# A change to a kernel

A Trainium2 kernel in Tile. Each change is traced through the code before it is run; then its result is given, and at the end why.

## The inputs

From the reference program:

~~~python
D_MODEL = 2048
BATCH = 1
SEQ = 256
DEPTH = 2
HEAD_DIM = 128
MIX_WIDTH = 2048
Q_BLOCK = 128
ROPE_THETA = 10000.0
EPS = 1e-6
MASKED = -1e30
FORCED = 1e9
NSA_HEADS = 8
NSA_KV_GROUPS = 2
NSA_CMP_LEN = 32
NSA_CMP_STRIDE = 16
NSA_CMP_HIDDEN = 256
NSA_SEL_LEN = 64
NSA_SEL_TOPN = 16
NSA_WINDOW = 512
DIFF_HEADS = 4
DIFF_QK_DIM = 64
DIFF_V_DIM = 128
DSA_HEADS = 12
DSA_KV_HEADS = 4
IDX_HEADS = 16
IDX_DIM = 64
DSA_TOPK_MAX = 256
MEM_HEADS = 4
MEM_LEN = 256
EVEN_SPLITS = (
    NSA_HEADS * HEAD_DIM,
    6 * NSA_KV_GROUPS * HEAD_DIM,
    NSA_HEADS * 3,
    NSA_HEADS * HEAD_DIM,
    DIFF_HEADS * 2 * DIFF_QK_DIM,
    DIFF_HEADS * 2 * DIFF_QK_DIM,
    DIFF_HEADS * DIFF_V_DIM,
    DIFF_HEADS * DIFF_V_DIM,
    MEM_HEADS * HEAD_DIM,
    MEM_HEADS * HEAD_DIM,
)
EVEN_IN = sum(EVEN_SPLITS)
ODD_IN = sum(ODD_SPLITS)
DEPTH_2 = 1
POOL_WIDTH = 1024
POOL_WINDOWS = (2, 4, 8, 16)
POOL_GROUPS = len(POOL_WINDOWS)
POOL_GROUP = POOL_WIDTH // POOL_GROUPS
def setup_inputs(seed=0):
    out = dict(first_inputs(seed))
    for name, value in second_inputs(seed + 1).items():
        if name != "x":
            out[name + "_2"] = value
    return out
def setup_inputs(seed=0):
    import zlib
    import numpy as np
    out = dict(_drawn_inputs(seed))
    spreads = {}
    factors = {'norm_gain': 3.049,
     'mem_norm_gain': 8.0,
     'mem_qk_gain': 8.0,
     'nsa_qk_gain': 8.0,
     'diff_qk_gain': 5.539,
     'diff_lambda': 7.103,
     'diff_subln_gain': 6.381,
     'dsa_qk_gain': 8.0,
     'g_mix_2': 4.806,
     'g_cross_2': 8.0,
     'g_mem_2': 8.0,
     'g_ffn_2': 64.0,
     'g_final_2': 7.839}
    for name, (base, spread) in spreads.items():
        noise = np.random.default_rng([zlib.crc32(name.encode()), seed]).standard_normal(out[name].shape)
        drawn = base * np.exp(spread * noise) if base else spread * noise
        out[name] = __import__('jax').numpy.asarray(drawn.astype(out[name].dtype))
    for name, factor in factors.items():
        out[name] = (out[name] * factor).astype(out[name].dtype)
    return out
~~~

## The kernel

This version passes the check below. Parts that the changes do not touch are left out, as marked.

~~~python
from collections import deque
from contextlib import ExitStack
import numpy as np
import concourse.bass as bass
import concourse.tile as tile
from concourse import mybir
from concourse._compat import with_exitstack
F32 = mybir.dt.float32
F32R = mybir.dt.float32r
BF = mybir.dt.bfloat16
I32 = mybir.dt.int32
U32 = mybir.dt.uint32
AF = mybir.ActivationFunctionType
OP = mybir.AluOpType
AX = mybir.AxisListType
# ... lines 16 to 18 left out
D = 2048
# ... lines 20 to 22 left out
NG, NGM0, MG, GMIX, GCROSS, GMEM, GFFN = 0, 1, 2, 3, 4, 5, 6
# ... lines 24 to 35 left out
def _constants():
    c = np.zeros((128, C_TOT), np.float32)
    def put(name, a):
        o, w = C_OFF[name]
        a = np.asarray(a, np.float32)
        a = a.reshape(a.shape[0], -1)
        c[:a.shape[0], o:o + w] = a
    put("ident", np.eye(128))
    for dim, nm in ((128, "128"), (64, "64")):
# ... lines 45 to 48 left out
        cs = np.concatenate([np.cos(ang), np.cos(ang)], 1).reshape(2, 128, dim).transpose(1, 0, 2)
        sn = np.concatenate([-np.sin(ang), np.sin(ang)], 1).reshape(2, 128, dim).transpose(1, 0, 2)
# ... lines 51 to 59 left out
    put("cmpmask", np.where(ok, 0.0, NEG).reshape(2, 128, 15).transpose(1, 0, 2))
# ... lines 61 to 66 left out
    put("fold", fold.reshape(128, 30))
# ... lines 68 to 70 left out
    put("dmul", n.reshape(2, 128, 256).transpose(1, 0, 2))
# ... lines 72 to 80 left out
    put("pool", pool.reshape(2, 128, 4, 256).transpose(1, 2, 0, 3))
    return c
class Piece:
    def __init__(self, gen):
        self.gen, self.wait, self.turn = gen, (), 0
        self.done, self.value = False, None
    def ready(self):
        return all(p.done for p in self.wait)
class Flow:
    WINDOW = 4
    def __init__(self):
        self.side = deque()
        self.turn = 0
        self.rate = 2
    def add(self, gen):
        p = Piece(gen)
        self.side.append(p)
        return p
    def pump(self, n=None):
        ready = []
        for p in self.side:
            if p.ready():
                ready.append(p)
# ... lines 104 to 106 left out
        for p in ready[:self.rate if n is None else n]:
# ... lines 108 to 115 left out
    def need(self, *pieces):
        while not all(p.done for p in pieces):
            assert self.pump(), "side work waits for work that is not there"
        return pieces[0].value if len(pieces) == 1 else [p.value for p in pieces]
    def finish(self):
        while self.side:
            assert self.pump(), "side work waits for work that is not there"
@with_exitstack
def stack_kernel(ctx: ExitStack, tc: tile.TileContext, io, upto=99, dbg=None):
    nc = tc.nc
# ... lines 126 to 132 stand in the diff
    ident = cp.tile([128, 128], F32, name="ident")
    nc.sync.dma_start(ident, io["consts"][:, :128])
    cst = lc.tile([128, C_OFF["dmul"][0] - 128], F32, name="cst")
    nc.sync.dma_start(cst, io["consts"][:, 128:C_OFF["dmul"][0]])
    def con(name, p=128):
        o, w = C_OFF[name]
        return cst[:p, o - 128:o - 128 + w]
    identb = lc.tile([128, 128], BF, name="identb")
    nc.vector.tensor_copy(identb, ident)
    causb = lc.tile([128, 128], BF, name="causb")
    nc.vector.tensor_copy(causb, con("causal"))
    gp = cp.tile([128, 7, KT], F32, name="gp")
    nc.sync.dma_start(gp, io["gains_p"])
    ones = lc.tile([128, 1], F32, name="ones")
    nc.gpsimd.memset(ones, 1.0)
    half_neg = cp.tile([128, 8], F32, name="half_neg")
    nc.gpsimd.memset(half_neg, -0.5)
    mg = lc.tile([128, 4], F32, name="mg")
    nc.sync.dma_start(mg, io["mem_gain_p"])
    mgain = lc.tile([128, 2], F32, name="mgain")
    for i in range(2):
        nc.vector.tensor_tensor(mgain[:, i:i + 1], mg[:, 2 * i:2 * i + 1], mg[:, 2 * i + 1:2 * i + 2],
# ... lines 155 to 178 stand in the diff
        nc.gpsimd.tensor_scalar(u[:p, :n], ss, inv_n, EPS, op0=OP.mult, op1=OP.add)
        nc.gpsimd.tensor_tensor(out, u[:p, :n], half_neg[:p, :n], op=OP.pow)
    def split_T(t, src, gain):
        if gain is None:
            nc.scalar.activation(t[:, 0, :], src, AF.Copy)
            nc.vector.tensor_tensor(t[:, 1, :], src, t[:, 0, :].bitcast(F32), op=OP.subtract)
        else:
            nc.scalar.activation(t[:, 0, :], src, AF.Copy, scale=gain)
            nc.vector.scalar_tensor_tensor(t[:, 1, :], src, gain, t[:, 0, :].bitcast(F32),
                                           op0=OP.mult, op1=OP.subtract)
    def row_scale(A, tot, bank):
        A.rstd = sp.tile([128, 2], F32, name="rstd", bufs=3)
        power_rstd(A.rstd, tot, 1.0 / D)
        pt = bank()
        for tb in range(2):
            nc.tensor.transpose(pt[:, tb * 128:(tb + 1) * 128],
                                A.rstd[:, tb:tb + 1].to_broadcast([128, 128]), ident)
# ... lines 196 to 208 stand in the diff
    def chunk_in(A, row, bank):
        c = len(A.T) // 4
        for kk in range(2):
            pt = bank(4)
            for j in range(2):
                for tb in range(2):
                    w = (2 * kk + j) * 128
                    nc.tensor.transpose(pt[:, 2 * j + tb, :], row[tb][:, w:w + 128], ident)
# ... lines 217 to 219 left out
        for tb in range(2):
            junk = sp.tile([128, 512], BF, name="junk", bufs=1)
            nc.scalar.activation(junk, row[tb], AF.Square, accum_out=A.ss[:, tb, c:c + 1])
        if c == 3:
            tot = sp.tile([128, 2], F32, name="xtot", bufs=2)
            nc.vector.tensor_reduce(tot, A.ss, axis=AX.X, op=OP.add)
            row_scale(A, tot, bank)
    def proj_N(blks, T, psum, order=None):
        P = [psum.tile([128, 512], F32, name="pp") for _ in range(2)]
        order = order or range(len(blks))
        for i, b in enumerate(order):
            hi, lo = split_block(blks[b])
            for part in range(2):
                for j in range(2):
                    h = T[2 * b + j]
                    w = slice(j * 512, (j + 1) * 512)
                    for tb in range(2):
                        t = slice(tb * 128, (tb + 1) * 128)
                        if part == 0:
                            mm(P[tb], h[:, 0, t], hi[:, w], i == 0 and j == 0, False)
                            mm(P[tb], h[:, 1, t], hi[:, w], False, False)
                        else:
                            mm(P[tb], h[:, 0, t], lo[:, w], False, i == len(blks) - 1 and j == 1)
            fl.pump()
        return P
    def proj_T(blks, T, psum, order=None):
        P = [psum.tile([128, 512], F32, name="pp").rearrange("p (j t) -> p j t", j=2) for _ in range(2)]
        order = order or range(len(blks))
        for i, b in enumerate(order):
            hi, lo = split_block(blks[b])
            for part in range(2):
                for j in range(2):
                    h = T[2 * b + j]
                    for c in range(4):
                        w = slice(j * 512 + c * 128, j * 512 + (c + 1) * 128)
                        o = P[c // 2][:, c % 2, :]
                        if part == 0:
                            mm(o, hi[:, w], h[:, 0, :], i == 0 and j == 0 and c % 2 == 0, False)
                            mm(o, hi[:, w], h[:, 1, :], False, False)
                        else:
                            mm(o, lo[:, w], h[:, 0, :], False, i == len(blks) - 1 and j == 1 and c % 2 == 1)
            fl.pump()
        return P
    def proj_small(src, n, hT, bank):
        hi, lo = [], []
# ... lines 265 to 267 left out
        while k < KT:
            m = min(per, KT - k)
            hi, lo = split_block(src[:, k * n:(k + m) * n])
            for j in range(m):
                w = slice(j * n, (j + 1) * n)
                mm(P, hi[:, w], hT[k][:, 0, :], k == 0, False)
                mm(P, hi[:, w], hT[k][:, 1, :], False, False)
                mm(P, lo[:, w], hT[k][:, 0, :], False, k == KT - 1)
                k += 1
        return P
    def blocks(name, c):
# ... lines 279 to 285 stand in the diff
        def bank(n=None):
            t = sd.tile([128, 512], F32, name="sd")
            return t if n is None else t.rearrange("p (a b) -> p a b", a=n)
        main = {"raw", "dv", "zr", "th", "xc", "xT", "vs", "vw", "kTs", "kTw", "rows", "rawT"}
        def t2(name):
            if name in main:
                return ap.tile([128, 512], F32, name=name, tag="t2m", bufs=12)
            return ap.tile([128, 512], F32, name=name, tag="t2s", bufs=12)
        def t4(name):
            return ap.tile([128, 1024], F32, name=name, tag="t4", bufs=8)
        def t2p(name):
            return t2(name).rearrange("p (j t) -> p j t", j=2)
        def evac_N(P, rstd, name="raw"):
            out = []
            for tb in range(2):
                r = t2(name)
                nc.scalar.activation(r, P[tb], AF.Copy, scale=rstd[:, tb:tb + 1])
                out.append(r)
            return out
        def head_rms(raw, nh, dim):
            ss = lc.tile([128, 8], F32, name="hss", bufs=4)
            for h in range(nh):
                junk = sp.tile([128, 512], BF, name="junk", bufs=1)
                nc.scalar.activation(junk[:, :dim], raw[:, h, :], AF.Square, accum_out=ss[:, h:h + 1])
            r = lc.tile([128, 8], F32, name="hr", bufs=4)
            power_rstd(r[:, :nh], ss[:, :nh], 1.0 / dim)
            return r
        def rope(out, raw, cg, sg, nh, dim):
            p = raw.shape[0]
# ... lines 315 to 317 left out
            nc.gpsimd.tensor_tensor(t1, raw, cg[:, None, :].to_broadcast([p, nh, dim]), op=OP.mult)
            nc.vector.tensor_tensor(ta[:, :, :half], raw[:, :, half:],
                                    sg[:, None, :half].to_broadcast([p, nh, half]), op=OP.mult)
            nc.vector.tensor_tensor(ta[:, :, half:], raw[:, :, :half],
                                    sg[:, None, half:].to_broadcast([p, nh, half]), op=OP.mult)
            nc.gpsimd.tensor_tensor(out, t1, ta, op=OP.add)
        def gain_tables(cg, sg, cos, sin, gain, nt, dim):
            p = cos.shape[0]
            half = dim // 2
            g = gain[:p, None, :].to_broadcast([p, nt, dim])
# ... lines 328 to 330 left out
        def transpose4(dst, src, nt, scale=None):
            pt = bank(4)
            for h in range(nt):
                nc.tensor.transpose(pt[:, h, :], src[:, h * 128:(h + 1) * 128], ident)
            if scale is None:
                nc.scalar.activation(dst, pt[:, :nt, :], AF.Copy)
            else:
                nc.scalar.activation(dst, pt[:, :nt, :], AF.Copy, scale=scale)
        def softmax_rows(S, n, W, sc, mult=None):
            m = lc.tile([128, 2], F32, name="smm", bufs=4)
            nc.vector.tensor_reduce(m[:, :n], S[:, :n, :W], axis=AX.X, op=OP.max)
# ... lines 342 to 348 left out
            for j in range(n):
                s = sc if isinstance(sc, float) else sc[:, j:j + 1]
                if mult is None:
                    nc.scalar.activation(p[:, j, :W], S[:, j, :W], AF.Exp, bias=nb[:, j:j + 1], scale=s,
                                         accum_out=l[:, j:j + 1])
                else:
                    nc.scalar.activation(p[:, j, :W], S[:, j, :W], AF.Exp, bias=nb[:, j:j + 1], scale=s)
                    nc.vector.scalar_tensor_tensor(p[:, j, :W], p[:, j, :W], 1.0, mult, op0=OP.mult,
                                                   op1=OP.mult, accum_out=l[:, j:j + 1])
# ... lines 358 to 363 left out
        def prob_T(pT, p, n, nsb, tb):
            pt = bank(4)
            for j in range(n):
                for sb in range(nsb):
                    nc.tensor.transpose(pt[:, j * nsb + sb, :], p[:, j, sb * 128:(sb + 1) * 128], ident)
            nc.scalar.activation(pT[:, :n, :nsb, tb * 128:(tb + 1) * 128],
                                 pt[:, :n * nsb, :].rearrange("p (j s) t -> p j s t", j=n), AF.Copy)
        def g_attn_head(qs, ks, sc, masks, causal, mult=None):
            pT = t4("pT").rearrange("p (j s t) -> p j s t", j=2, s=2)
            for tb in range(2):
                W = 128 * (tb + 1) if causal else 256
                t = slice(tb * 128, (tb + 1) * 128)
# ... lines 376 to 398 left out
        def z_in(P, bc):
            out = []
            for c in range(2):
                z = t2p("zr")
                nc.vector.tensor_tensor(z, P[c], bc[:, None, :].to_broadcast([128, 2, 256]), op=OP.mult)
                th = t2p("th")
                nc.scalar.activation(th, z, AF.Tanh, scale=0.5)
                nc.vector.scalar_tensor_tensor(th, th, 1.0, z, op0=OP.add, op1=OP.mult)
                out.append(th)
            return out
        class Mixed:
            def __init__(self, *order):
# ... lines 411 to 417 stand in the diff
                return self.T[k]
            def add(self, ks, gen):
                p = fl.add(gen)
                for k in ks:
                    self.piece[k] = p
            def gate(self, k, th, o):
                def gen():
                    yield [o]
# ... lines 426 to 429 left out
        def out_proj(name, Y, src, dst, nxt):
            for c in range(4):
                row = []
                for tb in range(2):
                    t = t2("xc")
                    nc.sync.dma_start(t, src[:, tb, c * 512:(c + 1) * 512])
                    row.append(t)
                P = proj_N(blocks(name, c), Y, pp, Y.order)
# ... lines 438 to 440 left out
                if nxt is not None:
                    chunk_in(nxt, row, bank)
        def g_prep(raw, dst, nh, dim, cg=None, sg=None, q_scale=None, rows_scale=False, scale=None, nt=4, rot=None):
            for tb in range(2):
# ... lines 445 to 448 left out
                src = raw[tb]
                if rot:
                    rot(src, tb)
                if cg is not None or rows_scale:
                    src = t2("qro")
                    o3 = src[:, :nh * dim].rearrange("p (h d) -> p h d", h=nh)
                    if cg is not None:
                        rope(o3, r3, cg[:, tb, :], sg[:, tb, :], nh, dim)
                        r3 = o3
                    if rows_scale:
                        nc.gpsimd.tensor_tensor(o3, r3, r[:, :nh, None].to_broadcast([128, nh, dim]), op=OP.mult)
                yield
                yield
                transpose4(dst[:, :, tb * 128:(tb + 1) * 128], src, nt, scale=scale)
                yield
        def heads4(name):
            return t4(name).rearrange("p (h t) -> p h t", h=4)
        def mem_kv(layer, A):
            raw = evac_N(proj_N(blocks("w_mem", 2 * layer), A.T, pp), A.rstd)
            kT = heads4("mkT")
            pk = fl.add(g_prep(raw, kT, 4, 128, rows_scale=True, scale=mgain[:, layer:layer + 1]))
            P = proj_N(blocks("w_mem", 2 * layer + 1), A.T, pp)
            v = t4("mv").rearrange("p (s c) -> p s c", s=2)
            for tb in range(2):
                nc.scalar.activation(v[:, tb, :], P[tb], AF.Copy, scale=A.rstd[:, tb:tb + 1])
            return kT, v, pk
        def mem_q(blks, A, mem):
            raw = evac_N(proj_N(blks, A.T, pp), A.rstd)
# ... lines 477 to 481 left out
            kT, v, pk = mem
            def pair(hh):
                hs = (2 * hh, 2 * hh + 1)
                yield [pq, pk]
                pT = yield from g_attn_head([qT[:, h, :] for h in hs], [kT[:, h, :] for h in hs],
                                            lambda tb: qs[:, tb, hs[0]:hs[0] + 2], None, False)
                return (yield from g_attn_out(
                    pT, [(lambda sb, h=h: v[:, sb, h * 128:(h + 1) * 128]) for h in hs], False))
            return [fl.add(pair(hh)) for hh in range(2)]
        def load_T(src):
            xs = []
            for b in range(4):
                for u in range(2):
                    t = t2("xT")
                    nc.sync.dma_start(t, src[b, :, u * 512:(u + 1) * 512])
                    xs.append(t)
            return xs
        def from_T(A, xs):
            acc = None
            for t in xs:
# ... lines 502 to 504 left out
            for t in xs:
                sq = t2("sq")
                nc.gpsimd.tensor_tensor(sq, t, t, op=OP.mult)
                if acc is None:
# ... lines 509 to 516 left out
            tot = sp.tile([128, 2], F32, name="xtot", bufs=2)
            nc.vector.tensor_copy(tot, ps[:, :2])
            row_scale(A, tot, bank)
        def layer0(la, xdst, nxt):
            M, X = Acts(MG), Acts(NG)
# ... lines 522 to 535 left out
            rstd, rbc = X.rstd, X.bc
# ... lines 537 to 558 left out
            for i in range(2):
                junk = sp.tile([128, 512], BF, name="junk", bufs=1)
# ... lines 561 to 585 left out
            def compress(kv):
# ... lines 587 to 616 left out
                ss = lc.tile([128, 8], F32, name="hss", bufs=4)
                for g in range(2):
                    junk = sp.tile([128, 512], BF, name="junk", bufs=1)
# ... lines 620 to 831 left out
        def layer1(la, X, mem1, xsrc, xdst, nxt):
            rstd, rbc = X.rstd, X.bc
# ... lines 834 to 840 left out
            for o in (0, 128):
# ... lines 842 to 844 left out
                tabs.append((cg, sg))
            def W_(c):
                return blocks("w_odd", c)
            iqT, iP = [], []
            def index_q(c):
                raw = evac_N(proj_N(W_(c), X.T, pp), rstd)
                iqT.append(heads4("iqT"))
                iP.append(fl.add(g_prep(raw, iqT[c], 8, 64, c64, s64)))
# ... lines 853 to 855 left out
            def g_index_k(Pg):
                nc.vector.tensor_copy(ikT, Pg)
                yield
                for tb in range(2):
                    t = slice(tb * 128, (tb + 1) * 128)
                    pt = bank(4)
                    nc.tensor.transpose(pt[:, 0, :80], ikT[:, t], ident[:80, :80])
                    ik = la.tile([128, 80], F32, name="ik", bufs=2)
                    nc.scalar.activation(ik, pt[:, 0, :80], AF.Copy, scale=rstd[:, tb:tb + 1])
# ... lines 865 to 871 left out
                    nc.tensor.transpose(pt[:, 0, :], ro.rearrange("p a d -> p (a d)"), ident)
# ... lines 873 to 875 left out
            iP.append(fl.add(g_index_k(proj_small(io["w_ik"], 80, X.T, bank))))
            index_q(1)
            selb = la.tile([128, 2, 256], BF, name="selb")
            def g_index(tb):
                yield iP
                t = slice(tb * 128, (tb + 1) * 128)
                W = 128 * (tb + 1)
                acc = la.tile([128, 256], F32, name="acc", bufs=2)
                for hh in range(8):
                    Ss = []
                    for j in range(2):
                        S = bank(2)
                        pr = slice(64 * j, 64 * j + 64)
                        mm(S[:, 0, :W], iqT[hh // 4][pr, hh % 4, t], kiT[pr, :W], True, True)
                        Ss.append(S)
# ... lines 891 to 909 left out
            raw = evac_N(proj_N(W_(2), X.T, pp), rstd)
            sP = [fl.add(g_index(tb)) for tb in (1, 0)]
            kP = fl.add(g_prep(raw, kT, 4, 128, *tabs[1], rows_scale=True))
            v = evac_N(proj_N(W_(3), X.T, pp), rstd, "dv")
            qsc = la.tile([128, 2, 12], F32, name="nqs")
            qT, qP = [None] * 3, [None] * 3
            def dsa_q(c):
                raw = evac_N(proj_N(W_(4 + c), X.T, pp), rstd)
# ... lines 918 to 931 left out
            mos = mem_q(W_(10), X, mem1)
            os = []
            for c in range(3):
                dsa_q(c)
                os += [fl.add(g_dsa(2 * c + u)) for u in range(2)]
            zm = z_in(proj_T(W_(11), X.T, pp), rbc)
            for c in range(2):
                Y.gate(12 + 2 * c, zm[c], mos[c])
            for c in range(3):
                z = z_in(proj_T(W_(7 + c), X.T, pp), rbc)
# ... lines 942 to 955 stand in the diff
            nc.sync.dma_start(posi, io["pos"])
            posf = lc.tile([128, 2], F32, name="posf", bufs=1)
            nc.vector.tensor_copy(posf, posi)
            ang = lc.tile([128, 2, 16], F32, name="ang", bufs=1)
            for tb in range(2):
                nc.vector.tensor_scalar(ang[:, tb, :], con("inv"), posf[:, tb:tb + 1], None, op0=OP.mult)
            cs = ap2.tile([128, 2, 2, 16], F32, name="cs")
            for f, shift in ((0, 0.25), (1, 0.0)):
# ... lines 964 to 967 left out
                src = ang
                for cc in _two_pi():
                    nc.vector.scalar_tensor_tensor(rr, kk, -cc, src, op0=OP.mult, op1=OP.add)
                    src = rr
# ... lines 972 to 977 left out
            nc.sync.dma_start(dmul, io["consts"][:, o:o + 512].rearrange("p (t s) -> p t s", t=2))
            dmask = ap2.tile([128, 2, 256], BF, name="dmask")
            nc.vector.tensor_scalar(dmask, dmul, 0.0, NEG, op0=OP.is_equal, op1=OP.mult)
            psc = ap2.tile([128, 8], F32, name="psc")
            nc.sync.dma_start(psc, io["pool_scale"])
            Y = Mixed(4, 5, 6, 7, 0, 1, 2, 3)
            def part_rope(raw, tb):
# ... lines 985 to 987 left out
                cb = cs[:, tb, 0, None, :].to_broadcast([128, 4, 16])
                sb = cs[:, tb, 1, None, :].to_broadcast([128, 4, 16])
# ... lines 990 to 997 left out
            def W_(c):
                return blocks("w_in2", c)
            kT, qT, v = [None] * 2, [None] * 2, [None] * 2
            kP, qP = [None] * 2, [None] * 2
            def dil_k(c):
                raw = evac_N(proj_N(W_(4 + c), X.T, pp), rstd)
                kT[c] = heads4("dkT")
                kP[c] = fl.add(g_prep(raw, kT[c], 4, 128, rot=part_rope))
            def dil_q(c):
                raw = evac_N(proj_N(W_(2 + c), X.T, pp), rstd)
                qT[c] = heads4("nqT")
                qP[c] = fl.add(g_prep(raw, qT[c], 4, 128, rot=part_rope))
            def dil_v(c):
                v[c] = evac_N(proj_N(W_(6 + c), X.T, pp), rstd, "dv")
# ... lines 1012 to 1022 left out
            def pool_in(c):
                pv = evac_N(proj_N(W_(c), X.T, pp), rstd, "dv")
                return pv, raw_block(io["w_pool"][c])
            def g_pool(g, pv, wpl):
                bm = t2p("bm")
                o = C_OFF["pool"][0] + g * 512
                nc.sync.dma_start(bm, io["consts"][:, o:o + 512].rearrange("p (s t) -> p s t", s=2))
# ... lines 1030 to 1032 left out
                for ct in range(2):
                    w = slice(gg * 256 + ct * 128, gg * 256 + (ct + 1) * 128)
# ... lines 1035 to 1037 left out
                nc.scalar.activation(mx, ps, AF.Copy)
                yield
                py = bank(2)
                for et in range(2):
                    for ct in range(2):
                        q = (2 * gg + ct) * 256 + et * 128
                        mm(py[:, et, :], wpl[:, q:q + 128], mx[:, ct, :], et == 0 and ct == 0, et == 1 and ct == 1)
                yield
                for et in range(2):
                    Y.put(2 * g + et, py[:, et, :], psc[:, 2 * g + et:2 * g + et + 1])
# ... lines 1048 to 1051 left out
                for i in (2 * c, 2 * c + 1):
                    Y.add([8 + 2 * i, 9 + 2 * i], g_dil(i))
            for c in range(2):
                p = pool_in(c)
                for g in (2 * c, 2 * c + 1):
                    Y.add([2 * g, 2 * g + 1], g_pool(g, *p))
            out_proj("w_out2", Y, xsrc, xdst, X2)
            if upto == 2:
                return
# ... lines 1061 to 1067 stand in the diff
            for c in range(2):
                nc.vector.tensor_tensor(ckT[:, 2 * c:2 * c + 2, :], P[c],
                                        M2.bc[:, None, :].to_broadcast([128, 2, 256]), op=OP.mult)
            P = proj_T(blocks("w_cross", 2), X2.T, pp)
            for c in range(2):
                nc.vector.tensor_tensor(cqT[:, 2 * c:2 * c + 2, :], P[c],
                                        X2.bc[:, None, :].to_broadcast([128, 2, 256]), op=OP.mult)
            Y = Mixed(0, 1)
            def g_cross(hh):
# ... lines 1077 to 1088 left out
            P = proj_N(blocks("w_cross", 1), M2.T, pp)
            for tb in range(2):
                nc.scalar.activation(cv[:, tb, :], P[tb], AF.Copy, scale=M2.rstd[:, tb:tb + 1])
            cvP.done = True
            out_proj("w_co", Y, xdst, xsrc, nxt)
        def dump(src):
            for c in range(4):
                for tb in range(2):
                    t = t2("xc")
# ... lines 1098 to 1104 stand in the diff
            return dump(xd0)
        with tc.tile_pool(name="ap1", bufs=1) as ap1:
            layer1(ap1, X1, mem1, xd0, xd1, XM if upto > 1 else None)
        if upto == 1:
            return dump(xd1)
        with tc.tile_pool(name="ap2", bufs=1) as ap2:
            mixer(ap2, XM, xd1, xd0, XC if upto > 2 else None, XP if upto > 3 else None)
# ... lines 1112 to 1121 stand in the diff
        scr = C[:, 64:, :].rearrange("p a b -> p (a b)")
        pos = [0]
        def carve(n):
            pos[0] += n
            assert pos[0] <= 64 * 256
            return scr[:, pos[0] - n:pos[0]]
        iota = pk.tile([128, 128], F32, name="iota")
        o = C_OFF["iota128"][0]
        nc.sync.dma_start(iota, io["consts"][:, o:o + 128])
        sk = carve(256).rearrange("p (a k) -> p a k", a=2)
        nc.sync.dma_start(sk, io["sub_keys"])
        eT = pk.tile([128, 3, 256], F32, name="eT")
        with ExitStack() as pu_stack:
            pu = pu_stack.enter_context(tc.tile_pool(name="pu", bufs=4, space=PSUM))
            pg = pu_stack.enter_context(tc.tile_pool(name="pg", bufs=2, space=PSUM))
            pq = pu_stack.enter_context(tc.tile_pool(name="pq", bufs=2, space=PSUM))
            qT = []
            for c in range(4):
                P = proj_T(blocks("w_pq", c), hT, pu)
                for u in range(2):
                    q = carve(512).rearrange("p (j t) -> p j t", j=2)
                    nc.vector.tensor_tensor(q, P[u], rbc[:, None, :].to_broadcast([128, 2, 256]), op=OP.mult)
# ... lines 1144 to 1156 left out
            def top16(v, i, src, tmp):
                iu = i.bitcast(U32)
                nc.vector.max(out=v[:, 0:8], in_=src)
                nc.vector.max_index(out=iu[:, 0:8], in_max=v[:, 0:8], in_values=src)
                nc.vector.match_replace(out=tmp, in_to_replace=v[:, 0:8], in_values=src, imm_value=-3e38)
# ... lines 1162 to 1165 left out
            def topk_steps():
                n = 0
                for tb in range(2):
                    t = slice(tb * 128, (tb + 1) * 128)
                    for hg in range(2):
                        st = []
                        for a in range(2):
# ... lines 1173 to 1176 left out
                            nc.scalar.activation(s, ps, AF.Copy)
                            st.append(s)
                        n += 1
                        for h in range(4):
# ... lines 1181 to 1184 left out
                            nc.gpsimd.tensor_tensor(
                                cd.rearrange("p (i j) -> p i j", i=16),
                                v12[tb][0][:, hh, :, None].to_broadcast([128, 16, 16]),
                                v12[tb][1][:, hh, None, :].to_broadcast([128, 16, 16]), op=OP.add)
                            yield from top16(scv[tb][:, hh, :], sci[tb][:, hh, :], cd, cd2)
                    e1, e2, gate = e12[tb]
                    nc.vector.tensor_scalar(e1.bitcast(U32), sci[tb].bitcast(U32), 4, None, op0=OP.logical_shift_right)
                    nc.vector.tensor_scalar(e2.bitcast(U32), sci[tb].bitcast(U32), 15, None, op0=OP.bitwise_and)
# ... lines 1193 to 1196 left out
                    io16 = iota[:, None, None, :16].to_broadcast([128, 4, 16, 16])
                    for a in range(2):
                        for hg in range(2):
                            hs = slice(4 * hg, 4 * hg + 4)
                            w = oh[hg]
                            nc.vector.tensor_tensor(w, c12[tb][a][:, hs, :, None].to_broadcast([128, 4, 16, 16]), io16,
                                                    op=OP.is_equal)
                            nc.gpsimd.tensor_tensor(w, w, f12[tb][a][:, hs, None, :].to_broadcast([128, 4, 16, 16]),
                                                    op=OP.mult)
                            yield
                            nc.vector.tensor_reduce(e12[tb][a][:, hs, :], w, axis=AX.X, op=OP.add)
                            yield
                    nc.vector.tensor_tensor(gate, scv[tb], scv[tb][:, :, 0:1].to_broadcast([128, 8, 16]), op=OP.subtract)
                    nc.scalar.activation(gate, gate, AF.Exp)
                    den = gt[tb]
                    nc.vector.tensor_reduce(den[:, :8], gate, axis=AX.X, op=OP.add)
                    nc.vector.reciprocal(den[:, 8:], den[:, :8])
                    nc.vector.tensor_tensor(gate, gate, den[:, 8:, None].to_broadcast([128, 8, 16]), op=OP.mult)
                    pt = pq.tile([128, 4, 128], F32, name="pq")
                    for a in range(3):
                        nc.tensor.transpose(pt[:, a, :], e12[tb][a].rearrange("p h k -> p (h k)"), ident)
                    nc.vector.tensor_copy(eT[:, :, t], pt[:, :3, :])
                    yield
            def u_block(e2, nt, pool_lo):
                P = pu.tile([128, 512], F32, name="pp")[:, :256]
                for b in range(2):
                    hi, lo = split_block(io["w_u"][e2, b], nc.gpsimd if pool_lo and b else None)
                    for j in range(8):
                        k = 8 * b + j
                        w = slice(j * 128, (j + 1) * 128)
                        mm(P, hi[:, w], hT[k][:, 0, :], k == 0, False)
                        mm(P, hi[:, w], hT[k][:, 1, :], False, False)
                    for j in range(8):
                        k = 8 * b + j
                        mm(P, lo[:, j * 128:(j + 1) * 128], hT[k][:, 0, :], False, k == KT - 1)
                a = pk.tile([128, 256], F32, name="ua", bufs=2)
                nc.vector.tensor_tensor(a, P, rbc, op=OP.mult)
                if nt < 256:
                    nc.scalar.activation(C[:, e2, nt:], a[:, nt:], AF.Gelu_apprx_tanh)
                if nt:
                    nc.scalar.activation(a[:, :nt], a[:, :nt], AF.Gelu_apprx_tanh)
                    nc.gpsimd.tensor_tensor(C[:, e2, :nt], C[:, e2, :nt], a[:, :nt], op=OP.mult)
# ... lines 1239 to 1250 left out
            def g_quad(q4, n):
                ps = pg.tile([128, 4, 128], F32, name="pg")
                for u in range(4):
                    t = 4 * q4 + u
                    oh1 = pk.tile([128, 128], F32, name="oh1", bufs=3)
                    nc.gpsimd.tensor_scalar(oh1, iota, eT[:, 0, t:t + 1], None, op0=OP.is_equal)
                    oh2 = pk.tile([128, 128], F32, name="oh2", bufs=3)
                    nc.vector.tensor_scalar(oh2, iota, eT[:, 1, t:t + 1], eT[:, 2, t:t + 1], op0=OP.is_equal, op1=OP.mult)
                    mm(ps[:, u, :], oh1, oh2, u == 0, u == 3)
                t4_ = slice(4 * q4, 4 * q4 + 4)
                pe_ = ps.rearrange("p t e -> p e t")
                nc.vector.tensor_tensor(C[:, :n, t4_], C[:, :n, t4_], pe_[:, :n, :], op=OP.mult)
                if n < 128:
                    nc.scalar.activation(C[:, n:, t4_], pe_[:, n:, :], AF.Copy)
            q4 = 0
            for e2 in range(n0, 128):
                u_block(e2, 4 * q4, False)
                while q4 < 64 and q4 * (126 - n0) < 64 * (e2 + 1 - n0):
                    g_quad(q4, e2 + 1)
                    q4 += 1
            assert q4 == 64
# ... lines 1272 to 1282 stand in the diff
                        o = py[tb][2 * b + j]
                        w = slice(j * 512, (j + 1) * 512)
                        mm(o, c2[:, 0, t], hi[:, w], e2 == 0, False)
                        mm(o, c2[:, 1, t], hi[:, w], False, False)
                for tb in range(2):
                    t = slice(tb * 128, (tb + 1) * 128)
                    for j in range(2):
                        mm(py[tb][2 * b + j], c2[:, 0, t], lo[:, j * 512:(j + 1) * 512], False, e2 == 127)
        xs = []
# ... lines 1292 to 1298 stand in the diff
                nc.scalar.activation(junk, t, AF.Square, accum_out=ss[:, tb, c:c + 1])
                xs.append(t)
        if upto == 4:
            for c in range(4):
                for tb in range(2):
                    nc.sync.dma_start(io["out"][:, tb, c * 512:(c + 1) * 512], xs[2 * c + tb])
            return
        tot = sp.tile([128, 2], F32, name="xtot", bufs=2)
        nc.vector.tensor_reduce(tot, ss, axis=AX.X, op=OP.add)
# ... lines 1308 to 1314 stand in the diff
                nc.vector.scalar_tensor_tensor(t, t, rstd[:, tb:tb + 1], g, op0=OP.mult, op1=OP.mult)
                nc.sync.dma_start(io["out"][:, tb, c * 512:(c + 1) * 512], t)
def _two_pi():
    out, rest = [], 2.0 * np.pi
    for _ in range(3):
        m, e = np.frexp(rest)
        c = float(np.ldexp(np.floor(np.ldexp(m, 9)), int(e) - 9))
        out.append(c)
        rest -= c
    out.append(float(np.float32(rest)))
    return out
def _blocks(w, cols):
    w = np.asarray(w)
    nk = w.shape[0] // 256
    return np.stack([w[:, c:c + 512].reshape(nk, 2, 128, 512).transpose(0, 2, 1, 3).reshape(nk, 128, 1024)
                     for c in cols])
def _prep(inp):
    a = {}
    def rows(v):
        return np.ascontiguousarray(v.reshape(2, 128, D).transpose(1, 0, 2))
    def pk(v):
        return v.reshape(KT, 128).T
    def colsT(v):
        return v.T.reshape(4, 4, 128, 256).transpose(0, 2, 1, 3).reshape(4, 128, 1024)
    a["x"] = rows(inp["x"][0])
    a["xT"] = colsT(inp["x"][0])
    a["memT"] = colsT(inp["mem"][0])
    a["mem2T"] = colsT(inp["mem_2"][0])
    a["consts"] = _constants()
    a["gains_p"] = np.stack([pk(inp["norm_gain"][0]), pk(inp["norm_gain"][1]), pk(inp["mem_norm_gain"]),
                             pk(inp["g_mix_2"][0]), pk(inp["g_cross_2"][0]), pk(inp["g_mem_2"][0]),
                             pk(inp["g_ffn_2"][0])], 1)
    a["mem_gain_p"] = np.ascontiguousarray(inp["mem_qk_gain"].reshape(4, 128).T)
    a["rows"] = np.concatenate([inp["nsa_qk_gain"][0].ravel(), inp["diff_qk_gain"][0].ravel(),
                                inp["diff_subln_gain"][0].ravel(), inp["diff_lambda"][0].ravel(),
                                inp["dsa_qk_gain"][0].ravel()])[None]
    wm = inp["mem_w_kv"]
    a["w_mem"] = np.concatenate([_blocks(wm[0], (0, 512)), _blocks(wm[1], (0, 512))])
    a["w_cross"] = np.concatenate([_blocks(inp["w_ck_2"][0], (0,)), _blocks(inp["w_cv_2"][0], (0,)),
                                   _blocks(inp["w_cq_2"][0], (0,))])
    we = inp["even_w_in"][0]
    a["w_even"] = _blocks(we, (1536, 2048, 1024, 0, 512, 5656, 3608, 4120, 4632, 2584, 3096, 5144, 6168))
    a["w_ag"] = np.ascontiguousarray(we[:, 2560:2584].reshape(KT, 128, 24).transpose(1, 0, 2)).reshape(128, KT * 24)
    a["w_out0"] = _blocks(inp["w_out"][0], (0, 512, 1024, 1536))
    a["cmp_w1"] = np.ascontiguousarray(
        inp["nsa_cmp_w1"][0].reshape(2, 8, 4, 128, 256).transpose(0, 1, 3, 2, 4)).reshape(2, 8, 128, 1024)
    a["cmp_w2"] = np.ascontiguousarray(inp["nsa_cmp_w2"][0].reshape(2, 2, 128, 128).transpose(2, 0, 1, 3))
    a["cmp_pe"] = np.ascontiguousarray(inp["nsa_cmp_pos"][0].transpose(2, 0, 1))
    wo = inp["odd_w_in"][0]
    a["w_odd"] = _blocks(wo, (2560, 3072, 1536, 2048, 0, 512, 1024, 3664, 4176, 4688, 5200, 5712))
    a["w_ik"] = np.ascontiguousarray(wo[:, 3584:3664].reshape(KT, 128, 80).transpose(1, 0, 2)).reshape(128, KT * 80)
    a["w_out1"] = _blocks(inp["w_out"][1], (0, 512, 1024, 1536))
    a["w_in2"] = _blocks(inp["w_in_2"][0], range(0, 4096, 512))
    a["w_pool"] = np.ascontiguousarray(
        inp["w_pool_2"][0].reshape(2, 2, 2, 128, 256).transpose(0, 3, 1, 2, 4)).reshape(2, 128, 1024)
    a["pool_scale"] = np.ascontiguousarray(inp["pool_scale_2"][0].reshape(8, 128).T)
    a["pos"] = np.ascontiguousarray(inp["positions_2"][0].reshape(2, 128).T)
    a["w_out2"] = _blocks(inp["w_out_2"][0], (0, 512, 1024, 1536))
    a["w_co"] = _blocks(inp["w_co_2"][0], (0, 512, 1024, 1536))
    a["w_pq"] = _blocks(inp["w_pq_2"][0], (0, 512, 1024, 1536))
# ... lines 1375 to 1381 stand in the diff
    import concourse.bacc as bacc
    nc = bacc.Bacc("TRN2", target_bir_lowering=False, num_devices=1)
    io = {k: nc.dram_tensor(k, v.shape, mybir.dt.from_np(v.dtype), kind="ExternalInput").ap()
          for k, v in arrays.items()}
    for nm in ("xd0", "xd1"):
        io[nm] = nc.dram_tensor(nm, (128, 2, D), F32, kind="Internal").ap()
    io["out"] = nc.dram_tensor("out_0_dram", (128, 2, D), F32, kind="ExternalOutput").ap()
    with tile.TileContext(nc, schedule_with_timeline_sim=True) as tc:
        stack_kernel(tc, io, upto)
    return nc
def kernel(**inputs):
# ... lines 1393 to 1396 left out
    return r.results[0]["out_0_dram"].transpose(1, 0, 2).reshape(1, 256, D)
~~~

## The check

Each version is built for the chip and then run in the instruction-level simulator with its race detector on. The run must end, and the outputs must be finite and agree with the reference within bounds. A version can fail by a data race, a semaphore race, a deadlock, NaN or inf, wrong values, a read of memory that it has not written, or a refusal by the build. The simulator fills memory that was never written with NaN and refuses most reads of bytes that still belong to an earlier tile. Tile gives a tile its slot at its first write; tiles of one tag take their slots in the order in which the code first writes them, while other ready work may be reordered; a deadlock over slots is found when the kernel is built.

## Change 1, to the kernel above

~~~diff
--- before.py
+++ after.py
@@ -126,7 +126,7 @@
     fl = Flow()
     cp = ctx.enter_context(tc.tile_pool(name="cp", bufs=1))
     sp = ctx.enter_context(tc.tile_pool(name="sp", bufs=4))
-    hp = ctx.enter_context(tc.tile_pool(name="hp", bufs=16))
+    hp = ctx.enter_context(tc.tile_pool(name="hp", bufs=8))
     lay = ctx.enter_context(ExitStack())
     W = {"pool": lay.enter_context(tc.tile_pool(name="wp", bufs=1)), "raw": 4, "hi": 2, "lo": 2}
     lc = lay.enter_context(tc.tile_pool(name="lc", bufs=1))
@@ -155,24 +155,28 @@
                                 op=OP.mult)
     def mm(out, lhsT, rhs, start, stop):
         nc.tensor.matmul(out, lhsT=lhsT, rhs=rhs, start=start, stop=stop, skip_group_check=True)
-    def raw_block(src):
+    def raw_block(src, pool=None):
         n = src.shape[1]
-        raw = W["pool"].tile([128, 1024], F32, name="wr", bufs=W["raw"])[:, :n]
+        if pool is None:
+            raw = W["pool"].tile([128, 1024], F32, name="wr", bufs=W["raw"])[:, :n]
+        else:
+            raw = pool.tile([128, 1024], F32, name="hT")
         nc.sync.dma_start(raw, src)
         return raw
-    def split_block(src, lo_eng=None):
+    def split_block(src, lo_eng=None, pool=None):
         n = src.shape[1]
-        raw = raw_block(src)
+        raw = raw_block(src, pool)
         hi = W["pool"].tile([128, 1024], F32R, name="wh", bufs=W["hi"])[:, :n]
         nc.scalar.activation(hi, raw, AF.Copy)
         lo = W["pool"].tile([128, 1024], F32R, name="wl", bufs=W["lo"])[:, :n]
         (lo_eng or nc.vector).tensor_tensor(lo, raw, hi.bitcast(F32), op=OP.subtract)
         return hi, lo
     ring = [0]
-    def new_T():
-        ring[0] += 1
-        pool = hp if (ring[0] - 1) % 26 < 16 else W["yp"]
-        return pool.tile([128, 2, 256], F32R, name="hT")
+    def new_pair(pool=None):
+        if pool is None:
+            ring[0] += 1
+            pool = hp if (ring[0] - 1) % 13 < 8 else W["yp"]
+        return pool.tile([128, 2, 2, 256], F32R, name="hT")
     def power_rstd(out, ss, inv_n):
         u = sp.tile([128, 8], F32, name="pr", bufs=4)
         p, n = ss.shape
@@ -196,13 +200,15 @@
         A.bc = sp.tile([128, 256], F32, name="rbc", bufs=3)
         nc.vector.tensor_copy(A.bc, pt[:, :256])
     class Acts:
-        def __init__(self, gsel, pool=None):
-            self.gsel, self.pool = gsel, pool
+        def __init__(self, gsel, pair=new_pair):
+            self.gsel, self.pair = gsel, pair
             self.T = []
             self.rstd = self.bc = None
             self.ss = sp.tile([128, 2, 4], F32, name="xss", bufs=5)
         def new(self):
-            self.T.append(self.pool.tile([128, 2, 256], F32R, name="hT") if self.pool else new_T())
+            if len(self.T) % 2 == 0:
+                self.two = self.pair()
+            self.T.append(self.two[:, len(self.T) % 2])
             return self.T[-1]
         def gain(self):
             return gp[:, self.gsel, len(self.T) - 1:len(self.T)]
@@ -279,7 +285,7 @@
         a = io[name]
         return [a[c, b] for b in range(a.shape[1])]
     with lay:
-        W["yp"] = lay.enter_context(tc.tile_pool(name="yp", bufs=10))
+        W["yp"] = lay.enter_context(tc.tile_pool(name="yp", bufs=5))
         ap = lay.enter_context(tc.tile_pool(name="ap", bufs=1))
         pp = lay.enter_context(tc.tile_pool(name="pp", bufs=4, space=PSUM))
         sd = lay.enter_context(tc.tile_pool(name="sd", bufs=4, space=PSUM))
@@ -411,7 +417,9 @@
                 self.order = order
                 self.T, self.piece = [None] * KT, [None] * KT
             def put(self, k, src, gain=None):
-                self.T[k] = new_T()
+                if k % 2 == 0:
+                    self.two = new_pair()
+                self.T[k] = self.two[:, k % 2]
                 split_T(self.T[k], src, gain)
             def __getitem__(self, k):
                 fl.need(self.piece[k])
@@ -942,14 +950,6 @@
                 for u in range(2):
                     Y.gate(4 * c + 2 * u, z[u], os[2 * c + u])
             out_proj("w_out1", Y, xsrc, xdst, nxt)
-        class Pairs:
-            def __init__(self):
-                self.left = []
-            def tile(self, shape, dt, name):
-                if not self.left:
-                    t = t4("mhT").bitcast(F32R).rearrange("p (k a t) -> p k a t", k=2, a=2)
-                    self.left = [t[:, 1], t[:, 0]]
-                return self.left.pop()
         def mixer(ap2, X, xsrc, xdst, X2, nxt):
             rstd = X.rstd
             posi = lc.tile([128, 2], I32, name="posi", bufs=1)
@@ -1061,7 +1061,7 @@
             ckT = ap2.tile([128, 4, 256], F32, name="ckT")
             cv = ap2.tile([128, 2, 512], F32, name="cv")
             cqT = ap2.tile([128, 4, 256], F32, name="cqT")
-            M2 = Acts(GMEM, Pairs())
+            M2 = Acts(GMEM, lambda: t4("mhT").bitcast(F32R).rearrange("p (k a t) -> p k a t", k=2, a=2))
             mx = load_T(io["mem2T"])
             from_T(M2, mx)
             P = proj_T(blocks("w_cross", 0), M2.T, pp)
@@ -1098,7 +1098,7 @@
                     nc.sync.dma_start(t, src[:, tb, c * 512:(c + 1) * 512])
                     nc.sync.dma_start(io["out"][:, tb, c * 512:(c + 1) * 512], t)
         xd0, xd1 = io["xd0"], io["xd1"]
-        X1, XM, XC, XP = Acts(NGM0), Acts(GMIX), Acts(GCROSS), Acts(GFFN, hp)
+        X1, XM, XC, XP = Acts(NGM0), Acts(GMIX), Acts(GCROSS), Acts(GFFN, lambda: new_pair(hp))
         with tc.tile_pool(name="ap0", bufs=1) as ap0:
             mem1 = layer0(ap0, xd0, X1 if upto > 0 else None)
         if upto == 0:
@@ -1112,10 +1112,10 @@
         if upto <= 3:
             return dump(xd0 if upto == 2 else xd1)
         hT, rbc = XP.T, XP.bc
-    peer(nc, tc, io, xd1, hT, rbc, hp, sp, W, ident, mm, split_block, proj_T, blocks, power_rstd, upto)
-def peer(nc, tc, io, xd, hT, rbc, hp, sp, W, ident, mm, split_block, proj_T, blocks, power_rstd, upto):
+    peer(nc, tc, io, xd1, hT, rbc, hp, sp, W, ident, mm, split_block, proj_T, blocks, power_rstd, new_pair, upto)
+def peer(nc, tc, io, xd, hT, rbc, hp, sp, W, ident, mm, split_block, proj_T, blocks, power_rstd, new_pair, upto):
     with ExitStack() as es:
-        W.update(pool=es.enter_context(tc.tile_pool(name="wp2", bufs=1, reuse_waits="tile")), raw=3, hi=2, lo=2)
+        W.update(pool=es.enter_context(tc.tile_pool(name="wp2", bufs=1, reuse_waits="tile")), raw=4, hi=2, lo=2)
         cpool = es.enter_context(tc.tile_pool(name="Cp", bufs=1, reuse_waits="tile"))
         pk = es.enter_context(tc.tile_pool(name="pk", bufs=1, reuse_waits="tile"))
         C = cpool.tile([128, 128, 256], F32, name="C")
@@ -1272,11 +1272,11 @@
         py_pool = es.enter_context(tc.tile_pool(name="py", bufs=1, space=PSUM, reuse_waits="tile"))
         py = [[py_pool.tile([128, 512], F32, name=f"py{tb}{d}") for d in range(4)] for tb in range(2)]
         for e2 in range(128):
-            c2 = pk.tile([128, 2, 256], F32R, name="c2", bufs=2)
+            c2 = new_pair(hp)[:, 0]
             nc.scalar.activation(c2[:, 0, :], C[:, e2, :], AF.Copy)
             nc.vector.tensor_tensor(c2[:, 1, :], C[:, e2, :], c2[:, 0, :].bitcast(F32), op=OP.subtract)
             for b in range(2):
-                hi, lo = split_block(io["w_v"][:, e2 * D + b * 1024:e2 * D + (b + 1) * 1024])
+                hi, lo = split_block(io["w_v"][e2, b], None, hp if (2 * e2 + b) % 10 >= 4 and e2 < 120 else None)
                 for tb in range(2):
                     t = slice(tb * 128, (tb + 1) * 128)
                     for j in range(2):
@@ -1292,7 +1292,7 @@
         ss = sp.tile([128, 2, 4], F32, name="xss", bufs=5)
         for c in range(4):
             for tb in range(2):
-                t = hp.tile([128, 512], F32, name="hT")
+                t = hp.tile([128, 1024], F32, name="hT")[:, :512]
                 nc.sync.dma_start(t, xd[:, tb, c * 512:(c + 1) * 512])
                 nc.vector.tensor_tensor(t, t, py[tb][c], op=OP.add)
                 junk = sp.tile([128, 512], BF, name="junk", bufs=1)
@@ -1308,7 +1308,7 @@
         rstd = sp.tile([128, 2], F32, name="rstd", bufs=3)
         power_rstd(rstd, tot, 1.0 / D)
         for c in range(4):
-            g = hp.tile([128, 512], F32, name="hT")
+            g = hp.tile([128, 1024], F32, name="hT")[:, :512]
             nc.sync.dma_start(g, io["g_final"][:, c * 512:(c + 1) * 512].to_broadcast([128, 512]))
             for tb in range(2):
                 t = xs[2 * c + tb]
@@ -1375,7 +1375,7 @@
     a["sub_keys"] = np.ascontiguousarray(np.stack([inp["sub_keys_1_2"][0].T, inp["sub_keys_2_2"][0].T], 1))
     a["w_u"] = np.ascontiguousarray(
         inp["w_u_2"][0].reshape(128, 128, 2, 8, 128).transpose(1, 2, 4, 3, 0)).reshape(128, 2, 128, 1024)
-    a["w_v"] = inp["w_v_2"][0].reshape(128, 128 * D)
+    a["w_v"] = inp["w_v_2"][0].reshape(128, 128, 2, 1024).transpose(1, 2, 0, 3)
     a["g_final"] = inp["g_final_2"][None]
     return {k: np.ascontiguousarray(v) for k, v in a.items()}
 def build(arrays, upto=99):
~~~

### Trace

1. The diff, in order.
 - `hp` goes from `bufs=16` to `bufs=8`.
 - `raw_block` and `split_block` gain a `pool`. With one, the raw tile is `[128, 1024]` F32 under the name `hT`.
 - `new_T` becomes `new_pair`: `[128, 2, 2, 256]` F32R, with a ring of 13 (8 in `hp`, 5 in `yp`).
 - `Acts.new` and `Mixed.put` take halves of a pair.
 - `yp` goes from 10 to 5 bufs.
 - `Pairs` is removed; `M2` gets a lambda over `t4("mhT")`, and `XP` gets `new_pair(hp)`.
 - `peer` receives `new_pair`, and its `raw` goes from 3 to 4.
 - `c2` moves from `pk` to an `hp` pair.
 - `w_v` is re-laid as `[128, 2, 128, 1024]`, and some of its raw blocks go to `hp`.
 - The final `t` and `g` tiles in `hp` become 4 KiB tiles, sliced to 512 columns.

2. Space. An old `hT` took 2*256*4 = 2048 B, and 16 of them took 32 KiB. A new pair is 4096 B, and 8 of them take 32 KiB. `yp` goes from 10*2 to 5*4 = 20 KiB, unchanged. In `peer`, `raw` 3→4 adds 4096 B and the removed `c2` (2*2048 B) takes off 4096 B. The sum is equal, so H for lack of space closes.

3. Is a pair's half still what the readers expect? `self.two[:, k % 2]` on `[128, 2, 2, 256]` gives `[128, 2, 256]`, so `h[:, 0, t]` and `h[:, 1, t]` keep their meaning. `Acts.new` at lengths 0, 2, ..., 14 takes a new pair, and at 1, 3, ..., 15 the second half. `chunk_in` relies on `c = len(A.T) // 4`, and the length still grows by one per call. For `M2`, the old `Pairs` list popped `t[:, 0]` first and then `t[:, 1]`; the new code yields the same halves in the same order.

4. Does `put` get an even k before its odd partner? `g_pool` writes `2 * g + et` with et 0, 1, which is even first with no yield between. The part of `gate` that puts is left out, as is the cross one. Its printed calls pass `12 + 2 * c` and `4 * c + 2 * u`, all even bases. If two generators interleaved between the two puts, `self.two` could be replaced; the deciding lines are left out. Nothing printed shows a fault here.

5. Ring pressure in `out_proj`. Y holds 8 pairs, and `nxt` takes 2 pairs per c. After c = 2 that is 8 + 6 = 14 against 13 slots. The old count was 16 + 12 = 28 against 26, so the excess is one pair then as well. The excess write waits for a Y tile whose last read is in `proj_N` of c = 3, and those matmuls do not need the waiting tile. `proj_N` reads `T[2 * b]` and `T[2 * b + 1]` in the same block, so both halves of a pair are released in the same block as before. `XP` in `hp` alone: 8 pairs for 8 slots, formerly 16 for 16. No new cycle shows.

6. The peer's value loop. `w_v` row: old columns `e2 * D + b * 1024` of a 128-row matrix; new `reshape(128, 128, 2, 1024).transpose(1, 2, 0, 3)` indexed `[e2, b]` gives `[128, 1024]` with element [p, w] = old [p, e2*2048 + b*1024 + w]. The values match. The unsliced `hT` raw tile has 1024 columns and n = 1024, so the shapes agree. `hi` and `lo` still come from `W["pool"]`.

 Slots: at e2 = 0, `c2` takes an `hp` slot once a pair of `XP.T` has been read for the last time by `u_block(127)`. 2*e2 + b is 0 and 1, so no raw goes to `hp`. At e2 = 2, indices 4 and 5 go to `hp`. At e2 = 60, 120 and 121 have residues 0 and 1, so they stay in `wr`. At e2 = 119, 238 and 239 (residues 8, 9) go to `hp`; from 120 on only `c2` does. Each raw dies with its `activation` and `tensor_tensor`, and each `c2` with its matmuls. None of these waits for a later `hT` tile, so the loop turns over.

7. The tail. The loop `for c in range(4): for tb in range(2):` creates `t = hp.tile([128, 1024], F32, name="hT")[:, :512]`, writes it by DMA, adds `py[tb][c]` and does `xs.append(t)`. That makes 4*2 = 8 tiles, and `hp` has 8 slots for the name `hT`. The earlier `c2` pairs are released after their last matmuls, so all eight `t` get slots: xs[0] to xs[7] fill `hp` completely.

8. When are they released? Their next use is in the last loop, `scalar_tensor_tensor(t, t, rstd[:, tb:tb + 1], g, ...)` with `t = xs[2 * c + tb]`, followed by the output `dma_start`. All eight are still needed after `rstd`, which itself needs `ss` from all eight squares.

9. What does the last loop ask for first? For c = 0: `g = hp.tile([128, 1024], F32, name="hT")[:, :512]`, then `dma_start(g, io["g_final"]...)`. That is the ninth live tile of the same name in the same pool. A slot comes free only after xs[0]'s output DMA, which needs the `scalar_tensor_tensor` on xs[0], which reads this very `g`. xs[1] reads the same `g`. xs[2] to xs[7] need the `g` of c = 1 to 3, which is written later still. No xs tile can be released without some `g`, and no `g` can start without a release. The cycle is closed.

10. Could the tag differ, so that `g` has its own slots? The only name given is `name="hT"` in both calls, with no `tag`. Elsewhere the code gives `tag="t2m"` expressly so that differently named tiles share, so here the name is the tag when none is given. Before the change, 8 xs and 4 g tiles made 12 against 16 slots, which never ran out. Now the peak is at least 9 against 8. Slicing to `[:, :512]` does not let two tiles share one slot.

11. Does a reordering escape it? First writes of one tag follow code order, so `g` of c = 0 comes after xs[7]. Even if `g` came sooner, it would hold a slot beside eight xs tiles, all needed before `rstd`. The early return `upto == 4` avoids the loop, but `build` defaults to `upto=99`.

12. Weighing. The layouts, the space and the value loop close on printed lines; the `put` interleaving rests on unseen lines and is only possible. The ninth `hT` tile is certain on every schedule and is met while slots are assigned, before any simulation. The forecast is a deadlock over the `hp` slots, found when the kernel is built.

Verdict before the run: it deadlocks (chance of passing: 3 in 100).

### Result

The version deadlocked.

~~~text
DeadlockException: Deadlock detected!
Tile hT_29515 (needed by I-29516, InstDMACopy from kernel.py::1312) is waiting for a slot of tag 'hT' (without tag= or offset=, a tile's tag is its name) of pool 'hp' (bufs=8); all of that tag's slots are held by hT_29469, hT_29474, hT_29479, hT_29484, hT_29489, hT_29494, hT_29499, hT_29504.
If the tiles on a line above must be live at the same time, raise bufs= for their tag or give some of them another tag.
  line 1395, in kernel: nc = build(arrays)
  line 1389, in build: with tile.TileContext(nc, schedule_with_timeline_sim=True) as tc:
~~~

## Trying a fix

Step 9 found it. hT_29515 is the first `g`; the eight holders from hT_29469 to hT_29504 are the `xs` tiles, filling `bufs=8` of `hp`. Each uses half its slot. Both `tb` halves need to share one 4 KiB tile per `c`, leaving slots for `g`.

~~~diff
--- before.py
+++ after.py
@@ -1292,6 +1292,7 @@
         ss = sp.tile([128, 2, 4], F32, name="xss", bufs=5)
         for c in range(4):
+            xt = hp.tile([128, 2, 512], F32, name="hT")
             for tb in range(2):
-                t = hp.tile([128, 1024], F32, name="hT")[:, :512]
+                t = xt[:, tb]
                 nc.sync.dma_start(t, xd[:, tb, c * 512:(c + 1) * 512])
                 nc.vector.tensor_tensor(t, t, py[tb][c], op=OP.add)
~~~

The tail now creates 4 `xt` tiles and 4 `g` tiles, at most 8 against 8 slots, with no added space. Each `xt[:, tb]` keeps the `[128, 512]` shape, and the halves do not overlap. The deadlock came near the end, so earlier slot demands were met. The risk left is a fault that the build error hid, such as the two halves of `self.two` being interleaved in left-out `put` callers; that seems unlikely. Chance of passing: 90 in 100.

The patched version passed the check.

The pass confirms that 4 `xt` and 4 `g` tiles fit 8 slots and keep values right; nothing ran on a chip. The patch cures the fault for the check and gives up nothing of the change. "Both `tb` halves need to share one 4 KiB tile per `c`" overstates: pairing at one `c` would already leave a slot for `g`. The `put` order was a guess at left-out lines; the pass found no fault there.

## Why change 1 failed

A tile must find a free slot at its first write, and a slot is free only after its tile's last use; the message adds that a tile without `tag=` or `offset=` uses its name as tag. The change kept the bytes of `hp` but halved the count. Before it, the tail's 8 + 4 = 12 tiles had 16 slots, so the write of `g` never depended on a release among them.

On a chip. The build stops while the instructions are being ordered, so no program exists and nothing reaches a chip.

The trace in hindsight. The forecast was right. Steps 7 to 9 decided it, and step 10 read the tag rule from `name="hT"`. Recounted and holding: 14 pairs against 13 ring slots, 28 against 26 before, 12 tail tiles against 16, residues 0 and 1 at `e2` = 60, and 8 and 9 at 119.

One sentence of step 6 is false: "None of these waits for a later `hT` tile". From `e2` = 2 on, most `c2` pairs are released only after matmuls on `hi` and `lo`, and these come from raw `hT` tiles of the same `e2`, written after `c2`. The loop still turns over, because one `e2` needs at most three such tiles (`c2` and two raws) against 8 slots.

Step 4 left the even-then-odd order in `put` open, because the lines for `gate` and the cross pieces are left out, and the failing build did not settle it. The patched version leaves those lines alone and passed, which closes the doubt for the check. The same pass bears out the layout claims and the conclusions of steps 3, 5 and 6.

To carry over. When a change packs two tiles into one slot and halves `bufs`, recount in slots, not bytes, the live tiles of every other user of that tag. Include any tile that must be written before the held ones can be released.
